# A change to a kernel

A Trainium2 kernel in raw Bass. Each change is traced through the code before it is run; then its result is given, and at the end why.

## The inputs

From the reference program:

~~~python
D_MODEL = 2048
BATCH = 1
SEQ = 256
DEPTH = 1
HEAD_DIM = 64
NSA_WIDTH = D_MODEL // 2
NSA_HEADS = NSA_WIDTH // HEAD_DIM
NSA_KV_HEADS = NSA_HEADS // 4
NSA_KV_WIDTH = NSA_KV_HEADS * HEAD_DIM
CMP_BLOCK = 32
CMP_STRIDE = 16
CMP_HIDDEN = 4 * HEAD_DIM
SEL_BLOCK = 64
SEL_TOPK = 16
WINDOW = 512
Q_BLOCK = 128
SEL_FORCE = 1.0e4
MLSTM_WIDTH = D_MODEL // 4
MLSTM_HEADS = 4
MLSTM_HEAD_DIM = MLSTM_WIDTH // MLSTM_HEADS
MLSTM_CHUNK = 64
MLSTM_CONV = 4
CONV_CHANNELS = D_MODEL // 4
CONV_WIDTH = 31
MIX_WIDTH = NSA_WIDTH + MLSTM_WIDTH + CONV_CHANNELS
IN_SPLITS = (NSA_WIDTH, NSA_KV_WIDTH, NSA_KV_WIDTH, NSA_KV_WIDTH, NSA_KV_WIDTH, NSA_KV_WIDTH, NSA_KV_WIDTH, 3 * NSA_HEADS, MLSTM_WIDTH, MLSTM_WIDTH, MLSTM_WIDTH, MLSTM_WIDTH, MLSTM_HEADS, MLSTM_HEADS, 2 * CONV_CHANNELS)
IN_WIDTH = sum(IN_SPLITS)
N_GROUPS = 4
EXPERTS_PER_GROUP = 8
N_EXPERTS = N_GROUPS * EXPERTS_PER_GROUP
EXPERT_HIDDEN = D_MODEL // 4
TOP_K_INNER = 2
MOE_BLOCK = 128
NORM_EPS = 1e-6
~~~

The reference program's inputs, by name, type and shape:

~~~text
x: float32 [1, 256, 2048]
attn_norm_g: float32 [1, 2048]
w_in: float32 [1, 2048, 5688]
cmp_pos_k: float32 [1, 32, 64]
cmp_w1_k: float32 [1, 2048, 256]
cmp_w2_k: float32 [1, 256, 64]
cmp_pos_v: float32 [1, 32, 64]
cmp_w1_v: float32 [1, 2048, 256]
cmp_w2_v: float32 [1, 256, 64]
nsa_out_g: float32 [1, 1024]
mlstm_conv_w: float32 [1, 4, 1024]
mlstm_conv_b: float32 [1, 1024]
mlstm_i_bias: float32 [1, 4]
mlstm_f_bias: float32 [1, 4]
mlstm_out_g: float32 [1, 512]
conv_w: float32 [1, 31, 512]
conv_b: float32 [1, 512]
conv_ln_g: float32 [1, 512]
conv_ln_b: float32 [1, 512]
w_out: float32 [1, 2048, 2048]
ffn_norm_g: float32 [1, 2048]
router_w_group: float32 [1, 2048, 4]
router_b_group: float32 [1, 4]
router_w_expert: float32 [1, 2048, 32]
router_b_expert: float32 [1, 4, 8]
expert_w_gate: float32 [1, 32, 2048, 512]
expert_w_up: float32 [1, 32, 2048, 512]
expert_w_down: float32 [1, 32, 512, 2048]
final_norm_g: float32 [2048]
~~~

## The kernel

This version passes the check below. Parts that the changes do not touch are left out, as marked.

~~~python
from contextlib import ExitStack
import concourse.bass as bass
import numpy as np
from concourse import mybir
F32 = mybir.dt.float32
I32 = mybir.dt.int32
ALU = mybir.AluOpType
ACT = mybir.ActivationFunctionType
AX = mybir.AxisListType.X
P = 128
T = 256
TT = T // P
D = 2048
DK = D // P
DH = 64
HEADS, GROUPS, HPG = 16, 4, 4
CMP_N, CMP_J = 15, 16
ML_H, ML_D = 4, 128
CT = 4
TAPS, ML_TAPS = 31, 4
# ... lines 21 to 24 left out
RING = 6
# ... lines 26 to 35 left out
COL = dict(zip(WIDTH, np.cumsum([0] + list(WIDTH.values()))[:-1].tolist()))
SMALL = WIDTH["gate"] + WIDTH["mi"] + WIDTH["mf"]
# ... lines 38 to 42 left out
        part, s = (name, 0) if name in ("small", "w1k", "w1v") else (name[:-1], int(name[-1]))
        if part in ("small", "mv", "mo", "vs", "vw"):
            units += [(n, part, "rows", s, t) for t in range(TT)]
        elif part in ("w1k", "w1v"):
# ... lines 47 to 53 left out
UNITS = projection_units()
# ... lines 55 to 60 left out
def units_with(part):
    return max(u for u, unit in enumerate(UNITS) if unit[1] == part) + 1
LATE = units_before("mv")
def unit_bank(u):
# ... lines 65 to 70 stand in the diff
PAR = {}
_at = 0
for _name, _n in (("attn_g", 16), ("nsa_g", 8), ("ml_g", 4), ("mconv_w", 32), ("mconv_b", 8), ("conv_b", 4),
# ... lines 74 to 76 left out
PAR_ROWS = _at
TAP_ROWS = TAPS * CT
def after(part, n):
# ... lines 80 to 91 stand in the diff
          conv_ln_b, w_out, ffn_norm_g, router_w_group, router_b_group, router_w_expert, router_b_expert,
          expert_w_gate, expert_w_up, expert_w_down, final_norm_g, out):
    with ExitStack() as ctx:
        def sb(name, shape, dt=F32, stack=ctx):
            return stack.enter_context(nc.sbuf_tensor(name, shape, dt))
        def sem(name):
            return ctx.enter_context(nc.semaphore(name))
        PS = ctx.enter_context(nc.psum_tensor("PS", [P, 8, 512], F32))
        ring = sb("ring", [P, RING, DK, 256])
        x1 = sb("x1", [P, TT, D])
        ident = sb("ident", [P, P])
        ones = sb("ones", [P, P])
        upto = sb("upto", [P, P])
        before = sb("before", [P, P])
        small_c = sb("small_c", [P, 8])
        EPS_C, LN_EPS_C, ONE_C, ZERO_C = (small_c[:, i:i + 1] for i in range(4))
# ... lines 108 to 116 left out
        def mb(name, shape, dt=F32):
            return sb(name, shape, dt, mixer)
        mix = mb("mix", [P, DK, T])
# ... lines 120 to 123 left out
        hT = mb("hT", [P, DK, T])
        nsa_q = mb("nsa_q", [P, 8, T])
        tmp = nsa_q[:, 0:4, :]
        diag = nsa_q[:, 4:8, :].rearrange("p a b -> p (a b)").rearrange("p (t n) -> p t n", t=TT)
        keys = mb("keys", [P, 2, KEYS])
        vals = mb("vals", [P, 2, TT, 256])
        gates = mb("gates", [P, TT, SMALL])
        fi_b = mb("fi_b", [P, 8])
        par = mb("par", [P, PAR_ROWS])
# ... lines 133 to 138 stand in the diff
        av_ln = vals[:, 1, 1, 0:P]
        av_hd = mb("av_hd", [P, P])
        ml = mb("ml", [P, 12, TT, ML_H])
        gmb = mb("gmb", [P, ML_H, 3, P])
        prow, trow = gmb[:, 0, 0, :], gmb[:, 0, 1, :]
        kcv = gmb[:, :, :, :].rearrange("p a b c -> p (a b c)")[:, 0:1024].rearrange("p (a b) -> p a b", a=4)
# ... lines 145 to 160 stand in the diff
        Y2 = sb("Y2", [P, 2, D])
        sel = sb("sel", [P, TT, QUAD, SLOTS])
        selw = sb("selw", [P, TT, QUAD, SLOTS])
        SW = sb("SW", [P, 2, T])
# ... lines 165 to 186 left out
        w_loaded = [sem(f"w_loaded{s}") for s in range(RING)]
# ... lines 188 to 196 left out
        unit_done = sem("unit_done")
        unit_saved = sem("unit_saved")
# ... lines 199 to 222 left out
        s_turned = sem("s_turned")
        sT_ready = sem("sT_ready")
        num_done = sem("num_done")
        hm_ready = sem("hm_ready")
        hm_sq = sem("hm_sq")
        hm_root = sem("hm_root")
        hm_norm = sem("hm_norm")
# ... lines 230 to 235 left out
        cmp_saved = sem("cmp_saved")
        scored = sem("scored")
        biased = sem("biased")
        max_ready = sem("max_ready")
        exp_done = sem("exp_done")
        p_ready = sem("p_ready")
        p_turned = sem("p_turned")
# ... lines 243 to 248 stand in the diff
        o_normed = sem("o_normed")
        attn_out = sem("attn_out")
        out_done = sem("out_done")
# ... lines 252 to 315 left out
        slab_at = []
# ... lines 317 to 320 left out
        for first, _ in OUT_SLOTS:
# ... lines 322 to 324 left out
        def _(sp):
            for t in range(TT):
                sp.dma_start(x1[:, t, :], x[0, t * P:(t + 1) * P, :]).then_inc(x_loaded, 16)
            sp.wait_ge(par_loaded, 16 * PAR_DMAS)
            for n, name in enumerate(SLABS):
                if n >= RING:
                    sp.wait_ge(unit_done, units_through(n - RING))
                dst = ring[:, n % RING, :, :]
                if name == "small":
                    gate = COL["gate"]
                    ig = COL["mi"]
                    sp.dma_start(dst[:, :, 0:48], w_in_v[:, :, gate:gate + 48]).then_inc(small_loaded, 16)
                    sp.dma_start(dst[:, :, 48:56], w_in_v[:, :, ig:ig + 8]).then_inc(w_loaded[n % RING], 16)
                elif name in w1_v:
                    sp.dma_start(dst, w1_v[name]).then_inc(w_loaded[n % RING], 16)
                else:
                    c = COL[name[:-1]] + 256 * int(name[-1])
                    sp.dma_start(dst, w_in_v[:, :, c:c + 256]).then_inc(w_loaded[n % RING], 16)
            last_use = {n % RING: units_through(n) for n in range(len(SLABS))}
            for m, pair in enumerate(OUT_SLOTS):
# ... lines 345 to 351 stand in the diff
                        for g in range(2):
                            sp.dma_start(ring[64 * g:64 * g + 64, s, 4 * p:4 * p + 4, :],
                                         wo_heads[p, g, :, :, cols]).then_inc(w_loaded[pair[0]], 16)
                    sp.dma_start(ring[:, s, 8:16, :], wo_rest[:, :, cols]).then_inc(w_loaded[pair[0]], 16)
            def load_chunk(e, c, done, by=16):
                for dst, src in chunk_parts(e, c):
                    sp.dma_start(dst, src).then_inc(done, by)
            for c in range(CHUNKS):
                sp.wait_ge(out_done, TT * [2, 2, 3, 3, 4, 4][c])
                load_chunk(0, c, w_loaded[CHUNK_SLOT[c]])
            looped = (E - 1) // QUAD
            with sp.Fori(0, looped) as q:
                for i in range(1, QUAD + 1):
                    for c in range(CHUNKS):
                        sp.wait_ge(w_used[c], q * QUAD + i)
# ... lines 367 to 391 left out
            def step(ins):
                done[0] += 1
                ins.then_inc(const_step, 1)
                pool.wait_ge(const_step, done[0])
# ... lines 396 to 433 left out
        def _(pe):
# ... lines 435 to 478 left out
            def mlstm_scores():
# ... lines 480 to 482 left out
                for h in range(ML_H):
                    pe.matmul(PS[:, 4 + h, 0:P], mqk[:, h, 0:P], mqk[:, 4 + h, 0:P], start=True, stop=True)
                    pe.matmul(PS[:, 4 + h, P:3 * P], mqk[:, h, P:T], mqk[:, 4 + h, :], start=True, stop=True)\
# ... lines 486 to 491 stand in the diff
                        mm = pe.transpose(PS[:, 4 + h, i * P:(i + 1) * P], gmb[:, h, i, :], ident[:, :])
# ... lines 493 to 512 stand in the diff
                pe.wait_ge(unit_saved, units_with("w1v"))
                pe.wait_ge(s_ready, ML_H)
                for k in range(2):
                    mm = pe.transpose(PS[:, 4, k * P:(k + 1) * P], hid[:, k * P:(k + 1) * P], ident[:, :])
                mm.then_inc(hid_turned, 1)
            @piece
            def compressed():
# ... lines 520 to 532 left out
            def project(u):
                n, part, kind, s, i = UNITS[u]
                pe.wait_ge(w_loaded[n % RING], slab_at[n])
                if part == "small":
                    pe.wait_ge(small_loaded, 16)
                if part == "q":
                    pe.wait_ge(w_loaded[(n - 1) % RING], slab_at[n - 1])
                if kind == "hidden":
                    pe.wait_ge(blk_ready, 1)
                if u >= 4:
                    pe.wait_ge(unit_saved, u - 3 if u < LATE else max(u - 1, LATE))
                w = ring[:, n % RING, :, :]
                b = PS[:, unit_bank(u), :]
                for k in range(DK):
                    if kind == "rows":
                        cols = SMALL if part == "small" else 256
                        dst, lhs, rhs = b[:, 0:cols], hT[:, k, i * P:(i + 1) * P], w[:, k, 0:cols]
                    elif kind == "heads":
                        for g in range(2):
                            mm = pe.matmul(b[64 * g:64 * g + 64, 0:T],
                                           ring[:, n % RING - 1 + g, k, i * DH:(i + 1) * DH], hT[:, k, :],
                                           start=(k == 0), stop=(k == DK - 1))
                        continue
                    elif kind == "hidden":
                        r = 64 * (part == "w1v")
                        dst, lhs, rhs = b[r:r + 60, 0:256], blk[:, r // 64, k, :], w[:, k, :]
                    else:
                        dst, lhs, rhs = b[:, 0:T], w[:, k, i * P:(i + 1) * P], hT[:, k, :]
                    mm = pe.matmul(dst, lhs, rhs, start=(k == 0), stop=(k == DK - 1))
                mm.then_inc(unit_done, 1)
            pe.wait_ge(hT_ready, DK)
            for u in range(LATE):
                project(u)
                for piece in BETWEEN_PE.get(u, []):
# ... lines 567 to 648 stand in the diff
                    if m == 0:
                        pe.wait_ge(out_added, 4)
                    else:
# ... lines 652 to 657 left out
            def route_chunk(m):
                pe.wait_ge(xnT_ready, 2 * (m + 1))
                for k in range(4 * m, 4 * m + 4):
                    for t in range(TT):
# ... lines 662 to 668 stand in the diff
            turn_chunk(0)
            turn_chunk(1)
            out_part(6, everything, True, True)
# ... lines 672 to 816 left out
        def _(act):
# ... lines 818 to 837 left out
            def step(ins):
                act_n[0] += 1
                ins.then_inc(act_step, 1)
                act.wait_ge(act_step, act_n[0])
# ... lines 842 to 874 left out
            def ln_std():
                act.wait_ge(ln_sq, 1)
                act.activation(pT[:, 0, 0:T], PS[:, 6, 0:T], ACT.Sqrt, bias=LN_EPS_C).then_inc(ln_root, 1)
# ... lines 878 to 884 left out
            def decays():
                act.wait_ge(gm_ready, 1)
                for h in range(ML_H):
                    act.activation(gmb[:, h, 0, :], gmb[:, h, 0, :], ACT.Exp, bias=ml[:, 7, 0, h:h + 1])\
                        .then_inc(decay_ready, 1)
                    act.activation(gmb[:, h, 1:3, :], gmb[:, h, 1:3, :], ACT.Exp, bias=ml[:, 7, 1, h:h + 1])\
                        .then_inc(decay_ready, 1)
# ... lines 892 to 902 stand in the diff
                act.activation(ml[:, 11, :, :], ml[:, 10, :, :], ACT.Sqrt, bias=EPS_C, scale=1.0 / ML_D)\
                    .then_inc(hm_root, 1)
            @piece
# ... lines 906 to 912 stand in the diff
                act.wait_ge(hid_turned, 1)
                act.activation(hid[:, 256:512], PS[:, 4, 0:256], ACT.Copy).then_inc(hidT_ready, 1)
            @piece
            def compressed_save():
# ... lines 917 to 920 left out
                act.activation(vcs[0:CMP_N, :, :], PS[0:CMP_N, 6, 0:256].rearrange("n (g d) -> n g d", g=GROUPS),
                               ACT.Copy).then_inc(cmp_saved, 1)
            def save_unit(u):
                n, part, kind, s, i = UNITS[u]
                b = PS[:, unit_bank(u), 0:256]
                f, scale, c = ACT.Copy, 1.0, 2 * s + i
                if part == "cg":
                    dst, f = cgs[:, c, :], ACT.Sigmoid
                elif part == "ca":
                    dst = cin[:, c, TAPS - 1:]
                elif part in ("mq", "mk"):
                    dst = m_in[:, c + 4 * (part == "mk"), ML_TAPS - 1:]
                elif part == "small":
                    b = b[:, 0:SMALL]
                    step(act.activation(gates[:, i, 0:48], b[:, 0:48], ACT.Sigmoid, bias=ZERO_C))
                    return act.activation(gates[:, i, 48:56], b[:, 48:56], ACT.Copy)
# ... lines 937 to 943 stand in the diff
                    c0 = 16 + P * (part == "kw")
                    dst = keys[:, i, c0:c0 + 384].rearrange("d (t k) -> d t k", k=P)[:, ::2, :]
                    b = b.rearrange("d (t k) -> d t k", t=TT)
                elif part in ("vs", "vw"):
                    dst = vals[:, int(part == "vw"), i, :]
                elif part == "q":
                    dst, scale = nsa_q[:, 4 * s + i, :], DH ** -0.5
                else:
                    r = 64 * (part == "w1v")
                    dst, b, f = hid[r:r + 60, 0:256], b[r:r + 60], ACT.Silu
                if f == ACT.Copy:
                    return act.activation(dst, b, f, scale=scale)
                return act.activation(dst, b, f, bias=ZERO_C[0:b.shape[0]] if part != "w1v" else small_c[64:124, 3:4])
            for u in range(LATE):
                if u == units_before("q"):
                    act.wait_ge(g_spread, 1)
                act.wait_ge(unit_done, u + 1)
# ... lines 961 to 1023 stand in the diff
            act.wait_ge(ffn_summed, 1)
            act.activation(st[:, 8:10], st[:, 6:8], ACT.Sqrt, bias=EPS_C, scale=1.0 / D).then_inc(ffn_root, 1)
            copy_chunk(3)
            act.wait_ge(route_max, 1)
            act.activation(rt[:, 10, :], rt[:, 9, :], ACT.Exp, bias=ZERO_C).then_inc(route_exp, 1)
            act.activation(ro[:, 7, :, 0:EG], ro[:, 6, :, 0:EG], ACT.Exp, bias=ZERO_C).then_inc(route_exp, 1)
            act.wait_ge(xn_ready, TT)
            load_rows(fin_g[:, :], final_norm_g.partition_broadcast(P), fing_loaded)
            def save_gather(f, width):
                act.activation(XG[:, 2 * f:2 * f + 2, 0:width],
                               PS[:, 6 + f % 2, :].rearrange("p (k n) -> p k n", k=2)[:, :, 0:width],
                               ACT.Copy).then_inc(g_saved if width > SLOTS else ov_act, 1)
# ... lines 1036 to 1083 left out
        def _(dve):
            dve_n = [0]
            def step(ins):
                dve_n[0] += 1
                ins.then_inc(dve_step, 1)
                dve.wait_ge(dve_step, dve_n[0])
            def col(name, i):
                return par[:, PAR[name] + i:PAR[name] + i + 1]
# ... lines 1092 to 1181 left out
            dve.tensor_tensor(ml[:, 9, :, :], ml[:, 7, :, :], B, ALU.subtract).then_inc(gm_ready, 1)
# ... lines 1183 to 1188 left out
            dve.wait_ge(s_ready, ML_H)
            step(dve.tensor_reduce(ml[:, 6, 0, :], gmb[:, :, 0, :], AX, ALU.add))
            step(dve.tensor_reduce(ml[:, 6, 1, :], gmb[:, :, 1:3, :].rearrange("p h a b -> p h (a b)"), AX, ALU.add))
            step(dve.tensor_scalar(ml[:, 7, :, :], ml[:, 6, :, :], -1.0, None, ALU.mult))
# ... lines 1193 to 1284 stand in the diff
            dve.wait_ge(ffn_ssq, 4 * TT)
            dve.tensor_reduce(st[:, 6:8], ssq[:, :, :], AX, ALU.add).then_inc(ffn_summed, 1)
            dve.wait_ge(gain_loaded, 16)
            dve.wait_ge(ffn_root, 1)
            step(dve.reciprocal(st[:, 8:10], st[:, 8:10]))
            for t in range(TT):
                for c in range(4):
                    ins = dve.scalar_tensor_tensor(
# ... lines 1293 to 1297 left out
                ins.then_inc(xn_ready, 1)
# ... lines 1299 to 1466 left out
~~~

## The check

Each version is built for the chip and then run in the instruction-level simulator with its race detector on. The run must end, and the outputs must be finite and agree with the reference within bounds. A version can fail by a data race, a semaphore race, a deadlock, NaN or inf, wrong values, a read of memory that it has not written, or a refusal by the build. The simulator fills memory that was never written with NaN and refuses most reads of bytes that still belong to an earlier tile.

## Change 1, to the kernel above

~~~diff
--- before.py
+++ after.py
@@ -65,6 +65,7 @@
     return u % 4 if u < LATE else u % 2
 OUT_SLOTS = [(1, 2), (3, 4), (0, 5), (1, 2)]
 OUT_DMAS = 10
+OUT_ORDER = [(0, 1), (1, 1), (0, 0), (1, 0), (2, 1), (2, 0), (3, 1), (3, 0)]
 CHUNK_SLOT = [3, 4, 0, 5, 1, 2]
 CHUNK_DMAS = [2, 2, 2, 2, 1, 1]
 CHUNK_INC = [16 * n for n in CHUNK_DMAS]
@@ -80,12 +81,16 @@
     return units_before(part) + n
 BETWEEN_PE = {after("kc", 1): ["forget_sum", "ln_mean"], after("vc", 1): ["ln_square"],
               after("ks", 1): ["spread_gates"], after("vs", 0): ["mlstm_scores"],
-              after("q", 1): ["hidden_columns"], after("q", 5): ["compressed"]}
+              after("q", 1): ["hidden_columns"], after("q", 5): ["compressed"], after("vw", 0): ["mlstm_turn"]}
 BETWEEN_ACT = {after("kc", 0): ["conv_silu"], after("kc", 1): ["forget_logs"], after("vc", 1): ["ln_std"],
                after("kw", 0): ["conv_result"], after("vs", 0): ["decays"], after("q", 1): ["hidden_save"],
-               after("q", 5): ["compressed_save"]}
+               after("q", 5): ["compressed_save"], after("vw", 0): ["mlstm_saves"]}
 KEYS = 16 + 2 * 256
-ATT = [(p, g, t) for p in range(2) for t in range(TT) for g in range(2)]
+STEPS = [(0, 1), (1, 1), (0, 0), (1, 0)]
+BLOCKS_OF = [[(br, k) for k in range(t + 1) for br in range(2)] + [(2, 0)] for p, t in STEPS]
+PAIRS_BY = [sum(len(b) for b in BLOCKS_OF[:s]) for s in range(len(STEPS) + 1)]
+TILES_BY = [sum(2 * HPG * (t + 1) for p, t in STEPS[:s]) for s in range(len(STEPS) + 1)]
+LATE_STEPS = (len(UNITS) - LATE) * DK
 SLOPES = [2.0 ** (-8.0 * (h + 1) / HEADS) for h in range(HEADS)]
 def build(nc, x, attn_norm_g, w_in, cmp_pos_k, cmp_w1_k, cmp_w2_k, cmp_pos_v, cmp_w1_v, cmp_w2_v, nsa_out_g,
           mlstm_conv_w, mlstm_conv_b, mlstm_i_bias, mlstm_f_bias, mlstm_out_g, conv_w, conv_b, conv_ln_g,
@@ -133,6 +138,7 @@
         taps = mb("taps", [P, TAP_ROWS])
         vcs = mb("vcs", [32, GROUPS, DH])
         w2 = mb("w2", [P, 2, 2, DH])
+        sc_c = w2[:, :, :, :].rearrange("p a b c -> p (a b c)").rearrange("p (u g h n) -> p u g h n", u=2, g=2, h=HPG)
         cmask = mb("cmask", [P, P])
         dist = mb("dist", [P, 2, P])
         dist_c = mb("dist_c", [P, TT, 16])
@@ -145,16 +151,17 @@
         mv = mb("mv", [P, TT, 512])
         mo = mb("mo", [P, TT, 512])
         pT = mb("pT", [P, 2, 512])
+        pT_odd = mix[:, 8:12, :].rearrange("p a b -> p (a b)").rearrange("p (g n) -> p g n", g=2)
+        pT_of = [pT[:, :, :], pT_odd]
         hid = mb("hid", [P, 512])
         att = mb("att", [P, 4096])
         cin = att[:, 0:CT * 286].rearrange("p (c t) -> p c t", c=CT)
         m_in = att[:, 1152:1152 + 8 * 259].rearrange("p (c t) -> p c t", c=8)
         blk = att[:, 1152:1152 + 2 * CMP_J * 60].rearrange("p (b j n) -> p b j n", b=2, j=CMP_J)
-        sc = att[:, :].rearrange("p (u h b k) -> p u h b k", u=2, h=HPG, b=2)
-        osq = att[:, 0:2048]
-        oroot_b = att[:, 2048:4096]
-        sc_c = mb("sc_c", [P, 2, HPG, 16])
-        rs = mb("rs", [P, 2, 3, HPG, 3])
+        sc = [tile.rearrange("p (g h b k) -> p g h b k", g=2, h=HPG, b=2)
+              for tile in (att[:, :], x1[:, :, :].rearrange("p t d -> p (t d)"))]
+        osq = hid[:, :]
+        rs = mb("rs", [P, 2, 3, 2, HPG, 3])
         mixer.close()
         xn = sb("xn", [P, TT, DK, P])
         XG = sb("XG", [P, DK, QUAD * SLOTS])
@@ -243,6 +250,11 @@
         pT_ready = sem("pT_ready")
         pv_done = sem("pv_done")
         o_saved = sem("o_saved")
+        den_ready = sem("den_ready")
+        cmp_shifted = sem("cmp_shifted")
+        cmp_exp = sem("cmp_exp")
+        x_again = sem("x_again")
+        mo_gated = sem("mo_gated")
         osq_ready = sem("osq_ready")
         oms_done = sem("oms_done")
         oroot = sem("oroot")
@@ -345,7 +357,10 @@
                 if m < 3:
                     sp.wait_ge(unit_done, max(last_use[s] for s in pair))
                 else:
-                    sp.wait_ge(out_done, TT)
+                    sp.wait_ge(p_turned, 2 * PAIRS_BY[-1])
+                    for t in range(TT):
+                        sp.dma_start(x1[:, t, :], x[0, t * P:(t + 1) * P, :]).then_inc(x_again, 16)
+                    sp.wait_ge(out_done, 3)
                 for half, s in enumerate(pair):
                     cols = slice(512 * m + 256 * half, 512 * m + 256 * half + 256)
                     for p in range(2):
@@ -486,6 +501,7 @@
                         .then_inc(qk_done, 1)
             @piece
             def mlstm_turn():
+                pe.wait_ge(cmp_saved, 1)
                 for h in range(ML_H):
                     pe.wait_ge(s_ready, h + 1)
                     for i in range(3):
@@ -493,20 +509,22 @@
                     mm.then_inc(s_turned, 1)
             @piece
             def mlstm_values():
+                pe.wait_ge(unit_saved, units_with("mv"))
+                pe.wait_ge(biased, TILES_BY[-1])
                 for h in range(ML_H):
                     pe.wait_ge(sT_ready, h + 1)
-                    s, v = pT[:, h % 2, :], slice(h * ML_D, (h + 1) * ML_D)
-                    pe.matmul(PS[:, 4 + h, 0:P], s[:, 0:P], mv[:, 0, v], start=True, stop=True)
-                    pe.matmul(PS[:, 4 + h, P:T], s[:, P:2 * P], mv[:, 0, v], start=True, stop=False)
-                    pe.matmul(PS[:, 4 + h, P:T], s[:, 2 * P:3 * P], mv[:, 1, v], start=False, stop=True)\
+                    v, b, c = slice(h * ML_D, (h + 1) * ML_D), 2 + h // 2, h % 2 * T
+                    pe.matmul(PS[:, b, c:c + P], gmb[:, h, 0, :], mv[:, 0, v], start=True, stop=True)
+                    pe.matmul(PS[:, b, c + P:c + T], gmb[:, h, 1, :], mv[:, 0, v], start=True, stop=False)
+                    pe.matmul(PS[:, b, c + P:c + T], gmb[:, h, 2, :], mv[:, 1, v], start=False, stop=True)\
                         .then_inc(num_done, 1)
             @piece
             def mlstm_columns():
                 pe.wait_ge(hm_norm, 1)
                 for h in range(ML_H):
                     for t in range(TT):
-                        mm = pe.transpose(PS[:, 4 + h, t * P:(t + 1) * P], mo[:, t, h * ML_D:(h + 1) * ML_D],
-                                          ident[:, :])
+                        c = h % 2 * T + t * P
+                        mm = pe.transpose(PS[:, 2 + h // 2, c:c + P], mo[:, t, h * ML_D:(h + 1) * ML_D], ident[:, :])
                     mm.then_inc(hm_turned, 1)
             @piece
             def hidden_columns():
@@ -567,82 +585,111 @@
                     pieces[piece]()
             pe.wait_ge(unit_saved, LATE)
             pe.wait_ge(cmp_saved, 1)
-            tile, turn = [0], [0]
-            def scores(a):
-                p, g, t = ATT[a]
-                rows = slice(64 * g, 64 * g + 64)
+            late, pairs = [0], [0]
+            def late_step():
+                u, k = LATE + late[0] // DK, late[0] % DK
+                n, part, kind, s, i = UNITS[u]
+                if k == 0:
+                    pe.wait_ge(w_loaded[n % RING], slab_at[n])
+                    pe.wait_ge(unit_saved, max(u - 1, LATE))
+                mm = pe.matmul(PS[:, unit_bank(u), 0:256], hT[:, k, i * P:(i + 1) * P], ring[:, n % RING, k, :],
+                               start=(k == 0), stop=(k == DK - 1))
+                if k == DK - 1:
+                    mm.then_inc(unit_done, 1)
+                late[0] += 1
+            def fill(steps):
+                for _ in range(min(steps, LATE_STEPS - late[0])):
+                    late_step()
+            def scores(s, steps):
+                p, t = STEPS[s]
                 for i in range(HPG):
                     for c0, c1 in ((0, 272), (272, 528))[:t + 1]:
-                        if tile[0] >= 2:
-                            pe.wait_ge(biased, tile[0] - 1)
-                        pe.matmul(PS[:, 2 + tile[0] % 2, 0:c1 - c0], nsa_q[rows, 4 * p + i, t * P:(t + 1) * P],
-                                  keys[rows, p, c0:c1], start=True, stop=True).then_inc(scored, 1)
-                        tile[0] += 1
-            def attend(a):
-                p, g, t = ATT[a]
-                G = 2 * p + g
-                steps = [(0, k) for k in range(t + 1)] + [(1, k) for k in range(t + 1)] + [(2, 0)]
-                o = PS[64 * g:64 * g + 64, 6 + a % 2, :]
-                m0 = turn[0]
-                pe.wait_ge(p_ready, a + 1)
-                def turned(j):
-                    br, k = steps[j]
-                    m = m0 + j
+                        if pairs[0]:
+                            pe.wait_ge(biased, 2 * pairs[0])
+                        for g in range(2):
+                            rows = slice(64 * g, 64 * g + 64)
+                            mm = pe.matmul(PS[:, 2 + g, 0:c1 - c0], nsa_q[rows, 4 * p + i, t * P:(t + 1) * P],
+                                           keys[rows, p, c0:c1], start=True, stop=True)
+                        mm.then_inc(scored, 1)
+                        pairs[0] += 1
+                        fill(steps)
+            def turned(s, j):
+                br, k = BLOCKS_OF[s][j]
+                for g in range(2):
+                    m = 2 * (PAIRS_BY[s] + j) + g
                     if m >= 2:
                         pe.wait_ge(pT_ready, m - 1)
                     for i in range(HPG):
                         if br < 2:
-                            mm = pe.transpose(PS[:, 4 + m % 2, i * P:(i + 1) * P],
-                                              sc[:, a % 2, i, br, k * P:(k + 1) * P], ident[:, :])
+                            mm = pe.transpose(PS[:, 4 + g, i * P:(i + 1) * P],
+                                              sc[s % 2][:, g, i, br, k * P:(k + 1) * P], ident[:, :])
                         else:
-                            mm = pe.transpose(PS[0:16, 4 + m % 2, i * P:(i + 1) * P], sc_c[:, a % 2, i, :],
+                            mm = pe.transpose(PS[0:16, 4 + g, i * P:(i + 1) * P], sc_c[:, s % 2, g, i, :],
                                               ident[:, :])
                     mm.then_inc(p_turned, 1)
-                turned(0)
-                for j, (br, k) in enumerate(steps):
-                    if j + 1 < len(steps):
-                        turned(j + 1)
-                    m = m0 + j
-                    pe.wait_ge(pT_ready, m + 1)
-                    if j == 0 and a >= 2:
-                        pe.wait_ge(o_saved, a - 1)
+            def weighted(s, j):
+                p, t = STEPS[s]
+                br, k = BLOCKS_OF[s][j]
+                n = PAIRS_BY[s] + j
+                pe.wait_ge(pT_ready, 2 * n + 2)
+                if j == 0 and s >= 2:
+                    pe.wait_ge(attn_out, HPG * (s - 1))
+                for g in range(2):
+                    G, rhs = 2 * p + g, pT_of[n % 2][:, g, :]
                     lhs = vals[:, br, k, G * DH:(G + 1) * DH] if br < 2 else vcs[0:CMP_N, G, :]
-                    rhs = pT[:, m % 2, :] if br < 2 else pT[0:CMP_N, m % 2, :]
-                    pe.matmul(o, lhs, rhs, start=(j == 0), stop=(br == 2)).then_inc(pv_done, 1)
-                turn[0] += len(steps)
-            scores(0)
-            for a in range(len(ATT)):
-                if a + 1 < len(ATT):
-                    scores(a + 1)
-                project(LATE + a)
-                attend(a)
-            pe.wait_ge(o_saved, len(ATT))
-            mlstm_turn()
-            mlstm_values()
-            pe.wait_ge(unit_saved, len(UNITS))
-            for c in range(4):
-                pe.wait_ge(osq_ready, c + 1)
-                pe.matmul(PS[:, c, :], av_hd[:, :], osq[:, c * 512:(c + 1) * 512], start=True, stop=True)\
-                    .then_inc(oms_done, 1)
+                    mm = pe.matmul(PS[64 * g:64 * g + 64, 6 + s % 2, :], lhs, rhs if br < 2 else rhs[0:CMP_N],
+                                   start=(j == 0), stop=(br == 2))
+                mm.then_inc(pv_done, 1)
+            def attend(s, steps):
+                pe.wait_ge(p_ready, s + 1)
+                last = len(BLOCKS_OF[s]) - 1
+                for j in range(last + 1):
+                    turned(s, j)
+                    if j:
+                        weighted(s, j - 1)
+                    fill(steps)
+                weighted(s, last)
+            def mean_square(s):
+                pe.wait_ge(osq_ready, s + 1)
+                pe.matmul(PS[:, 6 + s % 2, :], av_hd[:, :], osq, start=True, stop=True).then_inc(oms_done, 1)
             def out_part(v, features, first, last):
-                m, t = v // TT, v % TT
+                m, t = OUT_ORDER[v]
                 a, b = OUT_SLOTS[m]
                 pe.wait_ge(w_loaded[a], out_at[m])
                 for k in features:
-                    if v == 0 and k < 8:
-                        pe.wait_ge(attn_out, k + 1)
+                    if k in (0, 4):
+                        pe.wait_ge(attn_out, HPG * (STEPS.index((k // 4, t)) + 1))
                     mm = pe.matmul(PS[:, v, :], mix[:, k, t * P:(t + 1) * P], ring[:, a:b + 1:b - a, k, :],
                                    start=(first and k == features[0]), stop=(last and k == features[-1]))
                 if last:
                     mm.then_inc(out_done, 1)
+            conv_f, ml_f, head_f = list(range(12, 16)), list(range(8, 12)), list(range(8))
+            everything = conv_f + ml_f + head_f
+            scores(0, 2)
+            scores(1, 3)
+            fill(24)
+            attend(0, 4)
+            scores(2, 3)
+            attend(1, 4)
+            mean_square(0)
+            scores(3, 3)
+            fill(LATE_STEPS)
+            mlstm_values()
             pe.wait_ge(conv_out, CT)
-            pe.wait_ge(oroot, 4)
-            for v in range(4):
-                out_part(v, [12, 13, 14, 15] + list(range(8)), True, False)
+            pe.wait_ge(unit_saved, len(UNITS))
+            out_part(0, conv_f, True, False)
+            mean_square(1)
+            attend(2, 0)
+            out_part(1, conv_f, True, False)
             mlstm_columns()
+            attend(3, 0)
+            mean_square(2)
             pe.wait_ge(hm_out, ML_H)
-            for v in range(4):
-                out_part(v, [8, 9, 10, 11], False, True)
+            out_part(0, ml_f + head_f, False, True)
+            mean_square(3)
+            out_part(1, ml_f + head_f, False, True)
+            out_part(2, everything, True, True)
+            out_part(3, everything, True, True)
             def turn_chunk(m):
                 pe.wait_ge(out_added, TT * (m + 1))
                 for f in range(2):
@@ -662,7 +709,7 @@
                         mm = pe.matmul(PS[:, t, 0:EG + E], xnT[:, k, t * P:(t + 1) * P], roww[:, k, :],
                                        start=(k == 0), stop=(k == DK - 1))
                 return mm
-            everything = list(range(DK))
+            pe.wait_ge(attn_out, HPG * len(STEPS))
             out_part(4, everything, True, True)
             out_part(5, everything, True, True)
             pe.wait_ge(roww_ready, 1)
@@ -892,11 +939,11 @@
                 act.activation(ml[:, 8, :, :], ml[:, 9, :, :], ACT.Exp, bias=ZERO_C).then_inc(decay_ready, 1)
             @piece
             def mlstm_saves():
+                act.wait_ge(den_ready, 1)
                 for h in range(ML_H):
                     act.wait_ge(s_turned, h + 1)
-                    if h >= 2:
-                        act.wait_ge(num_done, h - 1)
-                    act.activation(pT[:, h % 2, 0:3 * P], PS[:, 4 + h, 0:3 * P], ACT.Copy).then_inc(sT_ready, 1)
+                    act.activation(gmb[:, h, :, :], PS[:, 4 + h, 0:3 * P].rearrange("p (a b) -> p a b", a=3), ACT.Copy)\
+                        .then_inc(sT_ready, 1)
             @piece
             def mlstm_root():
                 act.wait_ge(hm_sq, 1)
@@ -906,7 +953,7 @@
             def mlstm_result():
                 for h in range(ML_H):
                     act.wait_ge(hm_turned, h + 1)
-                    act.activation(mix[:, 8 + h, :], PS[:, 4 + h, 0:T], ACT.Copy,
+                    act.activation(mix[:, 8 + h, :], PS[:, 2 + h // 2, h % 2 * T:h % 2 * T + T], ACT.Copy,
                                    scale=par[:, PAR["ml_g"] + h:PAR["ml_g"] + h + 1]).then_inc(hm_out, 1)
             @piece
             def hidden_save():
@@ -937,7 +984,7 @@
                 elif part == "mv":
                     dst = mv[:, i, s * 256:(s + 1) * 256]
                 elif part == "mo":
-                    dst, f = mo[:, i, s * 256:(s + 1) * 256], ACT.Sigmoid
+                    dst = mo[:, i, s * 256:(s + 1) * 256]
                 elif part in ("kc", "vc"):
                     dst = kcv[:, i + 2 * (part == "vc"), :]
                 elif part in ("ks", "kw"):
@@ -961,63 +1008,83 @@
                 save_unit(u).then_inc(unit_saved, 1)
                 for name in BETWEEN_ACT.get(u, []):
                     pieces[name]()
-            turn = [0]
-            def exponents(a):
-                p, g, t = ATT[a]
-                act.wait_ge(max_ready, a + 1)
-                u, w = a % 2, P * (t + 1)
+            late = [LATE]
+            def late_saves(n):
+                for u in range(late[0], late[0] + n):
+                    act.wait_ge(unit_done, u + 1)
+                    save_unit(u).then_inc(unit_saved, 1)
+                late[0] += n
+            def exponents(s, saves):
+                p, t = STEPS[s]
+                u, w = s % 2, P * (t + 1)
                 for i in range(HPG):
-                    for br in range(2):
-                        s = sc[:, u, i, br, 0:w]
-                        act.activation(s, s, ACT.Exp, bias=rs[:, u, 0, i, 1 + br:2 + br],
-                                       accum_out=rs[:, u, 1, i, 1 + br:2 + br])
-                    s = sc_c[:, u, i, :]
-                    e = act.activation(s, s, ACT.Exp, bias=rs[:, u, 0, i, 0:1], accum_out=rs[:, u, 1, i, 0:1])
-                e.then_inc(exp_done, 1)
-            def attend_saves(a):
-                p, g, t = ATT[a]
-                n = 2 * (t + 1) + 1
-                for j in range(n):
-                    m = turn[0] + j
-                    act.wait_ge(p_turned, m + 1)
-                    if m >= 2:
-                        act.wait_ge(pv_done, m - 1)
-                    rows = P if j < n - 1 else 16
-                    act.activation(pT[0:rows, m % 2, :], PS[0:rows, 4 + m % 2, :], ACT.Copy).then_inc(pT_ready, 1)
-                turn[0] += n
-                act.wait_ge(pv_done, turn[0])
-                rows = slice(64 * g, 64 * g + 64)
-                act.activation(mix[rows, 4 * p:4 * p + 4, t * P:(t + 1) * P],
-                               PS[rows, 6 + a % 2, :].rearrange("d (i q) -> d i q", i=HPG), ACT.Copy)\
-                    .then_inc(o_saved, 1)
-            exponents(0)
-            for a in range(len(ATT)):
-                if a + 1 < len(ATT):
-                    exponents(a + 1)
-                act.wait_ge(unit_done, LATE + a + 1)
-                save_unit(LATE + a).then_inc(unit_saved, 1)
-                attend_saves(a)
-            mlstm_saves()
+                    act.wait_ge(max_ready, HPG * s + i + 1)
+                    for g in range(2):
+                        for br in range(2):
+                            x_ = sc[u][:, g, i, br, 0:w]
+                            e = act.activation(x_, x_, ACT.Exp, bias=rs[:, u, 0, g, i, 1 + br:2 + br],
+                                               accum_out=rs[:, u, 1, g, i, 1 + br:2 + br])
+                    e.then_inc(exp_done, 1)
+                    if i == 1:
+                        late_saves(saves)
+                act.wait_ge(cmp_shifted, s + 1)
+                act.activation(sc_c[:, u, :, :, :], sc_c[:, u, :, :, :], ACT.Exp, bias=ZERO_C).then_inc(cmp_exp, 1)
+            def turned_saves(s, j):
+                br, k = BLOCKS_OF[s][j]
+                n = PAIRS_BY[s] + j
+                rows = P if br < 2 else 16
+                for g in range(2):
+                    act.wait_ge(p_turned, 2 * n + g + 1)
+                    if n >= 2:
+                        act.wait_ge(pv_done, n - 1)
+                    act.activation(pT_of[n % 2][0:rows, g, :], PS[0:rows, 4 + g, :], ACT.Copy).then_inc(pT_ready, 1)
+            def head_saves(s):
+                p, t = STEPS[s]
+                act.wait_ge(pv_done, PAIRS_BY[s + 1])
+                act.activation(mix[:, 4 * p:4 * p + 4, t * P:(t + 1) * P],
+                               PS[:, 6 + s % 2, :].rearrange("d (i q) -> d i q", i=HPG), ACT.Copy).then_inc(o_saved, 1)
+            def attend_saves(s, saves):
+                for j in range(len(BLOCKS_OF[s])):
+                    turned_saves(s, j)
+                    if j == 3:
+                        late_saves(saves)
+                head_saves(s)
+            def head_root(s):
+                act.wait_ge(oms_done, s + 1)
+                act.activation(PS[:, 6 + s % 2, :], PS[:, 6 + s % 2, :], ACT.Sqrt, bias=EPS_C).then_inc(oroot, 1)
+            exponents(0, 0)
+            late_saves(1)
+            exponents(1, 1)
+            late_saves(2)
+            attend_saves(0, 1)
+            exponents(2, 0)
+            late_saves(1)
+            attend_saves(1, 1)
+            head_root(0)
+            exponents(3, 0)
+            late_saves(1)
+            act.wait_ge(unit_saved, len(UNITS))
+            act.activation(mo[:, :, :], mo[:, :, :], ACT.Sigmoid, bias=ZERO_C).then_inc(mo_gated, 1)
+            head_root(1)
+            attend_saves(2, 0)
             mlstm_root()
-            for c in range(4):
-                act.wait_ge(oms_done, c + 1)
-                act.activation(oroot_b[:, c * 512:(c + 1) * 512], PS[:, c, :], ACT.Sqrt, bias=EPS_C)\
-                    .then_inc(oroot, 1)
+            attend_saves(3, 0)
             mlstm_result()
+            head_root(2)
+            head_root(3)
             load_rows(fin_g[:, :], ffn_norm_g[0].partition_broadcast(P), gain_loaded)
             def copy_chunk(m):
                 for f in range(2 * m, 2 * m + 2):
                     act.wait_ge(xn_turned, f + 1)
                     act.activation(xnT[:, 2 * f:2 * f + 2, :], PS[:, 2 + f % 2, :].rearrange("p (k n) -> p k n", k=2),
                                    ACT.Copy).then_inc(xnT_ready, 1)
-            act.wait_ge(attn_out, 8)
             for v in range(4 * TT):
                 if v == 6:
                     copy_chunk(0)
                     copy_chunk(1)
                 if v == 7:
                     copy_chunk(2)
-                m, t = v // TT, v % TT
+                m, t = OUT_ORDER[v]
                 act.wait_ge(out_added, v + 1)
                 act.activation(att[:, v * 512:(v + 1) * 512], x1[:, t, m * 512:(m + 1) * 512], ACT.Square,
                                bias=ZERO_C, accum_out=ssq[:, t, m:m + 1]).then_inc(ffn_ssq, 1)
@@ -1193,92 +1260,118 @@
             step(dve.tensor_tensor(ml[:, 6, :, :], ml[:, 6, :, :], ml[:, 7, :, :], ALU.max))
             dve.wait_ge(decay_ready, 2 * ML_H + 1)
             step(dve.tensor_tensor(ml[:, 6, :, :], ml[:, 6, :, :], ml[:, 8, :, :], ALU.max))
-            step(dve.reciprocal(ml[:, 7, :, :], ml[:, 6, :, :]))
+            dve.reciprocal(ml[:, 7, :, :], ml[:, 6, :, :]).then_inc(den_ready, 1)
             mo_v = mo[:, :, :].rearrange("p t (h d) -> p t h d", h=ML_H)
-            tile = [0]
-            turned = [sum(2 * (ATT[b][2] + 1) + 1 for b in range(a)) for a in range(len(ATT) + 1)]
-            def biases(a):
-                p, g, t = ATT[a]
-                u = a % 2
-                if a >= 2:
-                    dve.wait_ge(p_turned, turned[a - 1])
+            pairs = [0]
+            def biases(s):
+                p, t = STEPS[s]
+                u, w = s % 2, P * (t + 1)
+                if s >= 2:
+                    dve.wait_ge(p_turned, 2 * PAIRS_BY[s - 1])
                 for i in range(HPG):
-                    slope = SLOPES[(2 * p + g) * HPG + i]
                     for part in range(t + 1):
-                        b = PS[:, 2 + tile[0] % 2, :]
-                        dve.wait_ge(scored, tile[0] + 1)
+                        dve.wait_ge(scored, pairs[0] + 1)
                         off = 16 * (part == 0)
                         d = dist[:, 1 if part == t else 0, :].unsqueeze(1).broadcast_to([P, 2, P])
-                        if part == 0:
-                            dve.scalar_tensor_tensor(out=sc_c[:, u, i, :], in0=dist_c[:, t, :], scalar=slope,
-                                                     in1=b[:, 0:16], op0=ALU.mult, op1=ALU.add)
-                        dve.scalar_tensor_tensor(out=sc[:, u, i, :, part * P:(part + 1) * P], in0=d, scalar=slope,
-                                                 in1=b[:, off:off + 256].rearrange("p (a b) -> p a b", a=2),
-                                                 op0=ALU.mult, op1=ALU.add).then_inc(biased, 1)
-                        tile[0] += 1
-                dve.wait_ge(biased, tile[0])
-                w = P * (t + 1)
-                step(dve.tensor_reduce(rs[:, u, 0, :, 1:3], sc[:, u, :, :, 0:w], AX, ALU.max, negate=True))
-                step(dve.tensor_reduce(rs[:, u, 0, :, 0], sc_c[:, u, :, :], AX, ALU.max, negate=True))
-                dve.tensor_scalar(rs[:, u, 0, :, 0], rs[:, u, 0, :, 0], 1.0e20, None, ALU.min).then_inc(max_ready, 1)
-            def gated(a):
-                p, g, t = ATT[a]
-                u, w, G = a % 2, P * (t + 1), 2 * p + g
-                dve.wait_ge(exp_done, a + 1)
-                r = rs[:, u, 2, :, :]
-                step(dve.tensor_scalar(r, rs[:, u, 1, :, :], 1.0e-30, None, ALU.max))
+                        for g in range(2):
+                            slope = SLOPES[(2 * p + g) * HPG + i]
+                            b = PS[:, 2 + g, :]
+                            if part == 0:
+                                dve.scalar_tensor_tensor(out=sc_c[:, u, g, i, :], in0=dist_c[:, t, :], scalar=slope,
+                                                         in1=b[:, 0:16], op0=ALU.mult, op1=ALU.add)
+                            dve.scalar_tensor_tensor(out=sc[u][:, g, i, :, part * P:(part + 1) * P], in0=d, scalar=slope,
+                                                     in1=b[:, off:off + 256].rearrange("p (a b) -> p a b", a=2),
+                                                     op0=ALU.mult, op1=ALU.add).then_inc(biased, 1)
+                        pairs[0] += 1
+                    dve.wait_ge(biased, 2 * pairs[0])
+                    dve.tensor_reduce(rs[:, u, 0, :, i, 1:3], sc[u][:, :, i, :, 0:w], AX, ALU.max, negate=True)\
+                        .then_inc(max_ready, 1)
+                low = rs[:, u, 0, :, :, 0]
+                step(dve.tensor_reduce(low, sc_c[:, u, :, :, :], AX, ALU.max, negate=True))
+                step(dve.tensor_scalar(low, low, 1.0e20, None, ALU.min))
+                dve.tensor_tensor(sc_c[:, u, :, :, :], sc_c[:, u, :, :, :],
+                                  low.unsqueeze(3).broadcast_to([P, 2, HPG, 16]), ALU.add).then_inc(cmp_shifted, 1)
+            def gated(s):
+                p, t = STEPS[s]
+                u, w = s % 2, P * (t + 1)
+                r = rs[:, u, 2, :, :, :]
+                gate = gates[:, t, 24 * p:24 * p + 24].rearrange("p (g i b) -> p g i b", g=2, i=HPG)
+                dve.wait_ge(cmp_exp, s + 1)
+                dve.wait_ge(exp_done, HPG * (s + 1))
+                step(dve.tensor_reduce(rs[:, u, 1, :, :, 0], sc_c[:, u, :, :, :], AX, ALU.add))
+                step(dve.tensor_scalar(r, rs[:, u, 1, :, :, :], 1.0e-30, None, ALU.max))
                 step(dve.reciprocal(r, r))
-                step(dve.tensor_tensor(r, r, gates[:, t, G * 12:(G + 1) * 12].rearrange("p (i b) -> p i b", i=HPG),
-                                       ALU.mult))
+                step(dve.tensor_tensor(r, r, gate, ALU.mult))
+                for g in range(2):
+                    for i in range(HPG):
+                        for br in range(2):
+                            x_ = sc[u][:, g, i, br, 0:w]
+                            dve.tensor_scalar(x_, x_, rs[:, u, 2, g, i, 1 + br:2 + br], None, ALU.mult)
+                x_ = sc_c[:, u, :, :, :]
+                dve.tensor_tensor(x_, x_, rs[:, u, 2, :, :, 0:1].broadcast_to([P, 2, HPG, 16]), ALU.mult)\
+                    .then_inc(p_ready, 1)
+            def head_squares(s):
+                p, t = STEPS[s]
+                o = mix[:, 4 * p:4 * p + 4, t * P:(t + 1) * P]
+                dve.wait_ge(o_saved, s + 1)
+                if s:
+                    dve.wait_ge(oms_done, s)
+                dve.tensor_tensor(osq.rearrange("p (i q) -> p i q", i=HPG), o, o, ALU.mult).then_inc(osq_ready, 1)
+            def head_norm(s):
+                p, t = STEPS[s]
+                r = PS[:, 6 + s % 2, :]
+                dve.wait_ge(oroot, s + 1)
+                step(dve.reciprocal(r, r))
                 for i in range(HPG):
-                    for br in range(2):
-                        s = sc[:, u, i, br, 0:w]
-                        ins = dve.tensor_scalar(s, s, rs[:, u, 2, i, 1 + br:2 + br], None, ALU.mult)
-                s = sc_c[:, u, :, :]
-                dve.tensor_tensor(s, s, rs[:, u, 2, :, 0:1].broadcast_to([P, HPG, 16]), ALU.mult).then_inc(p_ready, 1)
+                    o = mix[:, 4 * p + i, t * P:(t + 1) * P]
+                    dve.scalar_tensor_tensor(out=o, in0=o, scalar=col("nsa_g", 4 * p + i), in1=r[:, i * P:(i + 1) * P],
+                                             op0=ALU.mult, op1=ALU.mult).then_inc(attn_out, 1)
+            def mlstm_heads():
+                dve.wait_ge(mo_gated, 1)
+                dve.wait_ge(den_ready, 1)
+                for h in range(ML_H):
+                    dve.wait_ge(num_done, h + 1)
+                    for t in range(TT):
+                        c = h % 2 * T + t * P
+                        dve.scalar_tensor_tensor(out=mo_v[:, t, h, :], in0=PS[:, 2 + h // 2, c:c + P],
+                                                 scalar=ml[:, 7, t, h:h + 1], in1=mo_v[:, t, h, :], op0=ALU.mult,
+                                                 op1=ALU.mult).then_inc(hm_ready, 1)
+                dve.wait_ge(hm_ready, 2 * ML_H)
+                sq = gmb[:, :, :, :].rearrange("p a b c -> p (a b c)")[:, 0:1024]\
+                    .rearrange("p (t h d) -> p t h d", t=TT, h=ML_H)
+                step(dve.tensor_tensor(sq, mo_v, mo_v, ALU.mult))
+                dve.tensor_reduce(ml[:, 10, :, :], sq, AX, ALU.add).then_inc(hm_sq, 1)
+            def mlstm_norm():
+                dve.wait_ge(hm_root, 1)
+                step(dve.reciprocal(ml[:, 11, :, :], ml[:, 11, :, :]))
+                dve.tensor_tensor(mo_v, mo_v, ml[:, 11, :, :].unsqueeze(3).broadcast_to([P, TT, ML_H, P]), ALU.mult)\
+                    .then_inc(hm_norm, 1)
             biases(0)
-            for a in range(len(ATT)):
-                if a + 1 < len(ATT):
-                    biases(a + 1)
-                gated(a)
-            dve.wait_ge(o_saved, len(ATT))
-            dve.wait_ge(p_turned, turned[-1])
-            heads = mix[:, 0:8, :].rearrange("p a b -> p (a b)")
-            for c in range(4):
-                o = heads[:, c * 512:(c + 1) * 512]
-                dve.tensor_tensor(osq[:, c * 512:(c + 1) * 512], o, o, ALU.mult).then_inc(osq_ready, 1)
-            dve.wait_ge(unit_saved, units_with("mo"))
-            for h in range(ML_H):
-                dve.wait_ge(num_done, h + 1)
-                for t in range(TT):
-                    dve.scalar_tensor_tensor(out=mo_v[:, t, h, :], in0=PS[:, 4 + h, t * P:(t + 1) * P],
-                                             scalar=ml[:, 7, t, h:h + 1], in1=mo_v[:, t, h, :], op0=ALU.mult,
-                                             op1=ALU.mult).then_inc(hm_ready, 1)
-            dve.wait_ge(hm_ready, 2 * ML_H)
-            sq = gmb[:, :, :, :].rearrange("p a b c -> p (a b c)")[:, 0:1024].rearrange("p (t h d) -> p t h d", t=TT,
-                                                                                         h=ML_H)
-            dve.wait_ge(s_turned, ML_H)
-            step(dve.tensor_tensor(sq, mo_v, mo_v, ALU.mult))
-            dve.tensor_reduce(ml[:, 10, :, :], sq, AX, ALU.add).then_inc(hm_sq, 1)
-            for c in range(4):
-                r = oroot_b[:, c * 512:(c + 1) * 512]
-                o = heads[:, c * 512:(c + 1) * 512]
-                dve.wait_ge(oroot, c + 1)
-                step(dve.reciprocal(r, r))
-                step(dve.tensor_tensor(o, o, r, ALU.mult))
-                for k in (2 * c, 2 * c + 1):
-                    dve.tensor_scalar(mix[:, k, :], mix[:, k, :], col("nsa_g", k), None, ALU.mult)\
-                        .then_inc(attn_out, 1)
-            dve.wait_ge(hm_root, 1)
-            step(dve.reciprocal(ml[:, 11, :, :], ml[:, 11, :, :]))
-            dve.tensor_tensor(mo_v, mo_v, ml[:, 11, :, :].unsqueeze(3).broadcast_to([P, TT, ML_H, P]), ALU.mult)\
-                .then_inc(hm_norm, 1)
+            biases(1)
+            gated(0)
+            gated(1)
+            biases(2)
+            head_squares(0)
+            gated(2)
+            head_norm(0)
+            biases(3)
+            head_squares(1)
+            gated(3)
+            head_norm(1)
+            mlstm_heads()
+            mlstm_norm()
+            head_squares(2)
+            head_squares(3)
+            head_norm(2)
+            head_norm(3)
             dve.wait_ge(router_loaded, 16 * ROUTER_DMAS)
             dve.tensor_tensor(roww[:, :, :], roww[:, :, :],
                               ffn_gc[:, :, :].rearrange("p c j -> p (c j)").unsqueeze(2)
                               .broadcast_to([P, DK, EG + E]), ALU.mult).then_inc(roww_ready, 1)
             for v in range(4 * TT):
-                m, t = v // TT, v % TT
+                m, t = OUT_ORDER[v]
+                if v == 0:
+                    dve.wait_ge(x_again, 16 * TT)
                 dve.wait_ge(out_done, v + 1)
                 y = x1[:, t, m * 512:(m + 1) * 512]
                 dve.tensor_tensor(y, PS[:, v, :], y, ALU.add).then_inc(out_added, 1)
~~~

### Trace

1. The hunks in order.
- OUT_ORDER gives (m, t) per output bank v.
- `mlstm_turn` and `mlstm_saves` move to after vw unit 0. STEPS, BLOCKS_OF, PAIRS_BY, TILES_BY and LATE_STEPS replace ATT.
- `sc_c` becomes a view of w2, `pT_odd` of mix 8:12, `sc[1]` of x1, `osq` of hid. rs doubles.
- Semaphores den_ready, cmp_shifted, cmp_exp, x_again and mo_gated are new.
- SP reloads x before OUT slot pair 3.
- PE: mLSTM values and columns go to banks 2 and 3. Scores come in pairs in banks 2/3, transposes in 4/5, heads in 6/7, and late projections are sliced by `fill`.
- ACT: mo is saved raw with one Sigmoid later; per-head exponents; roots in place in banks 6/7.
- DVE: `biases`, `gated`, `head_squares`, `head_norm`, `mlstm_heads`, `mlstm_norm`; the add loop follows OUT_ORDER.

2. Constants. BLOCKS_OF lengths are 5, 5, 3, 3, so PAIRS_BY = [0, 5, 10, 13, 16]. TILES_BY = [0, 16, 32, 40, 48]. The old code projected LATE+0..7, so LATE_STEPS = 128. PE fills 16, 24, 24, 20, 12, 20, 12 = 128. ACT saves 1, 1, 2, 1, 1, 1, 1 = 8. Both totals agree.

3. Does the late-unit interleave deadlock? Unit j ends at step 16(j+1).
- Step 32 (unit 2) waits for unit 0 saved, after `exponents(0)`, which needs only `biases(0)`.
- Step 48 (unit 3, in `fill(24)`) waits for unit 1 saved, inside `exponents(1,1)` at i = 1; all scores that this needs are already issued.
- `attend(0,4)` runs 64 to 84. Unit 4 ends at 80, in the fill of j = 3. ACT saves unit 4 after `turned_saves(0,3)`, whose pv_done >= 2 comes from `weighted(0,1)`, issued at j = 2.
- `attend(1,4)` runs 96 to 116; unit 6 ends at 112, again at j = 3, where ACT waits for it. Unit 7 starts at 112 needing unit 5 saved, done before `attend_saves(1)`.
- Unit 7 ends with `scores(3)`, which needs `biases(3)`, hence `head_norm(0)`, `head_root(0)` and `mean_square(0)`, issued before `scores(3)`. No cycle.

4. Second half. `mean_square(1)` needs `head_squares(1)`, after `biases(3)`. `head_root(1)` precedes `attend_saves(2)`. DVE then passes `head_norm(1)`, `mlstm_heads` (mo_gated already due) and gives hm_sq; ACT reaches `mlstm_root` after `attend_saves(2)`, fed by `attend(2)`. PE's `mlstm_columns` follows. `attend(3)` needs p_ready 4, given earlier, and attn_out 8. `mean_square(2)` needs o_saved 3. `mlstm_result` follows `attend_saves(3)`, so hm_out reaches 4. `mean_square(3)` needs osq_ready 4, then roots and norms 2 and 3. The chain closes.

5. SP: before m = 3 it waits for p_turned 32. PE needs only OUT pairs 0 and 1 to get there, loaded earlier. Then out_done 3 covers v = 0 and v = 2, the two users of pair (1,2) for m = 0. Expert loads wait for 4, 6, 8; m = 1 ends at v = 3, m = 2 at v = 5. Correct.

6. x1 as scores. Can the reload race with it? DVE's last write to sc[1] precedes p_ready 4, PE's last transpose precedes p_turned 32, and the DMA is issued after. DVE waits `x_again, 16 * TT`, the full count of both DMAs, which is the only wait the Trainium skill's DMA page accepts for landed data. Closed.

7. Do two mLSTM heads in one bank collide? `mlstm_values` signals num_done per head, and heads 0 and 1 share bank 2. By the Trainium skill's PSUM page, PE writing while DVE reads the same bank and quadrant is an error even at other columns. DVE reaches `mlstm_heads` only after `head_norm(1)`, hence oroot 2, hence `mean_square(1)`, issued after every value matmul; matmuls complete in program order. Ordered.

8. The same question for `mlstm_columns` and `mlstm_result` in banks 2/3. ACT first runs `attend_saves(3)`, waiting on p_turned values from `attend(3)`, issued after the last column transpose. Ordered.

9. Bank reuse elsewhere.
- Scores wait biased 2*pairs, so both banks are drained; g = 0 and g = 1, on different rows, use different banks.
- `turned` waits pT_ready m-1, meaning transpose m-2 is saved.
- `weighted(2,0)` and `weighted(3,0)` wait attn_out 4 and 8, after DVE's last read of bank 6 or 7.
- The two g groups in one bank are in different quadrants, so their start flags do not clear each other.
- Banks 0 and 1 keep the conv partial sums untouched until `out_part(..., False, True)`.
- Banks 2 and 3 for v = 2, 3 follow hm_out 4; banks 4 to 7 follow attn_out 16.

10. Bank 4 at `turned(0,0)` after `mlstm_saves`: m = 0 has no pT_ready wait. ACT saves vw unit 1 after `mlstm_saves`, and PE waited `unit_saved, LATE`. Whether vw follows q unit 5, which `pe.wait_ge(cmp_saved, 1)` needs, rests on omitted lines.

11. gmb: ACT overwrites it after den_ready (DVE reductions issued before it) and s_turned. PE reads after sT_ready. DVE squares into it after num_done 4. Closed.

12. Other aliases.
- sc_c is 256 floats, as w2; DVE's first write follows scored 1, after `compressed` on PE.
- mix 8:12 is last read by pair 15; `mlstm_result` comes after pv_done 16.
- osq is rewritten only after oms_done s.
- pT_of overwrite at n waits pv_done n-1, that is pair n-2 done.

13. Values. The gate slice 24p + 12g + 3i + b equals the old G*12 layout. The compressed branch adds the clamped negative max before Exp and sums on DVE, equal to the fused form; fully masked rows give 0 over 1e-30. Raw mo plus Sigmoid is the same function. No instruction takes two PSUM tensors except in place; `head_norm` reads one PSUM and one SBUF.

14. OUT_ORDER against chunks: `turn_chunk(0)` needs v = 0 and 2; its count 2 would be short, but `if m == 0: pe.wait_ge(out_added, 4)` covers it. Chunk 1 needs v = 3, count 4; chunks 2 and 3 need 6 and 8. Head gates by `STEPS.index` give 4, 8 for t = 1 and 12, 16 for t = 0.

15. `load_rows(fin_g...)` now precedes the end of `head_norm(2)` and `(3)`, which read mix and par. The place of fin_g is omitted; a clash with par cannot be shown. Omitted pool lines could also use an old count.

16. No printed line yields a fault. The riskiest new access is DVE's read of bank 2 beside PE's next head, closed by `dve.wait_ge(oroot, s + 1)` in `head_norm(1)`. The forecast is a pass, with residual risk in the unseen overlay and unit order.

Verdict before the run: it passes the check (chance of passing: 79 in 100).

### Result

The version passed the check. It also gave the right result on a Trainium2 chip.

## Why change 1 passed

A near version failed with a data race:

~~~text
RaceCondition: Single-core race (core 0)
READ(mo) without proper synchronization with prior op WRITE(mo) which is Activation instruction #198, but this READ is only synchronized with Activation instructions through #180.
Prior Instruction I-3156 : ACT Activation wait:S[unit_done]>=48 out=[dt.float32@mo_set+768:[[1024, 128], [1, 256]]] in=[dt.float32@PS_set+512:[[4096, 128], [1, 256]], 0, 1, 0] func=ActivationFunctionType.Copy  update:S[unit_saved]++1
[cut]
~~~

From that version to this one:

~~~diff
--- before.py
+++ after.py
@@ -1064,4 +1064,5 @@
             exponents(3, 0)
             late_saves(1)
+            act.wait_ge(unit_saved, len(UNITS))
             act.activation(mo[:, :, :], mo[:, :, :], ACT.Sigmoid, bias=ZERO_C).then_inc(mo_gated, 1)
             head_root(1)
~~~

The riskiest place is ACT reading its own recent output. Change 1 saves `mo` raw (`dst = mo[:, i, s * 256:(s + 1) * 256]`) and later runs one Sigmoid over all of `mo`, right after `late_saves(1)` has written its last quarter. `act.wait_ge(unit_saved, len(UNITS))` makes the Sigmoid wait for that save's own increment.

The near version lacks only this line. Its message names the prior write: the Copy that waits `S[unit_done]>=48`, reads PSUM at element 512 (bank 1) and writes `mo_set+768`, which is i = 1, s = 1. It increments `unit_saved`. The unsynchronized READ of `mo` was covered only through Activation #180, while the Copy is #198. The reader is not printed by instruction, but the differing line puts it at the Sigmoid.

The rule comes from the message. The Trainium skill's Vector engine page agrees: a same-engine read after write needs a semaphore, and it reports a stale read of a ScalarE accumulator output used as the next op's `scale`. It does not measure this tensor case.

Before the change the Sigmoid read PSUM during the save, and in the printed code ACT did not read `mo` itself. Its readers were other engines: DVE, behind `dve.wait_ge(unit_saved, units_with("mo"))`, and then PE in `mlstm_columns`, behind `hm_norm`. The near version on a chip: not run.

The trace in hindsight. The forecast was right. But the pass was reached without the place that decides the near version. Step 1 lists "one Sigmoid later", step 4 takes "mo_gated already due" as given, and step 13 closes it by value alone with "Raw mo plus Sigmoid is the same function". No step asks whether ACT's read waits for ACT's own write, and the added `unit_saved` wait is never quoted; step 16 ranks a bank 2 read as riskiest instead. The counts recount correctly: 128 late steps, 8 saves, pairs 0, 5, 10, 13, 16. Steps 10 and 15 rested on left-out lines (unit order, the place of `fin_g`, pool counts); the passing run, and the right result on the chip, settle those doubts for this version.

To carry over. When a function fused into a PSUM save is split into a raw save and a later pass over the same buffer on the same engine, check that the later instruction stands behind a wait that covers the last save, or an explicit drain, since issue order on ACT did not satisfy the race detector.
